# A change to a kernel

A Trainium2 kernel in raw Bass. Each change is traced through the code before it is run; then its result is given, and at the end why.

## The inputs

From the reference program:

~~~python
D_MODEL = 1024
BATCH = 1
SEQ = 1024
DEPTH = 2
DEC_BATCH = 8
DEC_SEQ = 4
PAST_LEN = 512
PAGE_SIZE = 128
HEAD_DIM = 128
N_MIXERS = 2
DIL_GROUPS = ((128, 1), (512, 4), (2048, 16))
N_GROUPS = len(DIL_GROUPS)
HEADS_PER_GROUP = 4
N_HEADS_A = N_GROUPS * HEADS_PER_GROUP
WIDTH_A_QKV = N_HEADS_A * HEAD_DIM
WIDTH_A_OUT = HEADS_PER_GROUP * HEAD_DIM
N_MEM = 256
MEM_HEADS = 4
WIDTH_MEM = MEM_HEADS * HEAD_DIM
N_HEADS_B = 8
WIDTH_B = N_HEADS_B * HEAD_DIM
CONV_W = 4
CHUNK = 64
BRANCH_A = WIDTH_A_OUT + WIDTH_MEM
BRANCH_B = WIDTH_B + WIDTH_MEM
IN_A = 3 * WIDTH_A_QKV + WIDTH_MEM + BRANCH_A
IN_B = 3 * WIDTH_B + 2 * N_HEADS_B + WIDTH_MEM + BRANCH_B
N_LAYERS_A = (DEPTH + 1) // 2
N_LAYERS_B = DEPTH // 2
N_BUCKETS = 32
MAX_EXACT = N_BUCKETS // 2
MAX_DIST = 2048
EPS = 1e-6
NEG = -1e30
SCALE = HEAD_DIM ** -0.5
kernel_name = 'dilated_swa_gated_delta_hybrid_step'
_drawn_inputs = setup_inputs
def setup_inputs(seed: int = 0) -> dict:
    key = jax.random.key(seed)
    ks = iter(jax.random.split(key, 32))
    def nrm(shape, scale):
        return jax.random.normal(next(ks), shape, jnp.float32) * scale
    def win(g):
        return (N_LAYERS_A, DEC_BATCH, min(DIL_GROUPS[g][0], PAST_LEN), HEADS_PER_GROUP, HEAD_DIM)
    mem_shape = (DEPTH, DEC_BATCH, N_MEM, MEM_HEADS, HEAD_DIM)
    dt = jnp.exp(jax.random.uniform(next(ks), (N_LAYERS_B, N_HEADS_B), jnp.float32,
                                    math.log(1e-3), math.log(1e-1)))
    return {
        'x_prompt': nrm((BATCH, SEQ, D_MODEL), 1.0),
        'x_sample': nrm((DEC_BATCH, DEC_SEQ, D_MODEL), 1.0),
        'cache_win_k0': nrm(win(0), 1.0),
        'cache_win_v0': nrm(win(0), 1.0),
        'cache_win_k1': nrm(win(1), 1.0),
        'cache_win_v1': nrm(win(1), 1.0),
        'cache_win_k2': nrm(win(2), 1.0),
        'cache_win_v2': nrm(win(2), 1.0),
        'state_conv': nrm((N_LAYERS_B, DEC_BATCH, CONV_W - 1, 3 * WIDTH_B), 1.0),
        'state_delta': nrm((N_LAYERS_B, DEC_BATCH, N_HEADS_B, HEAD_DIM, HEAD_DIM), 0.1),
        'cache_mem_k': nrm(mem_shape, 1.0),
        'cache_mem_v': nrm(mem_shape, 1.0),
        'mem_prompt': nrm((BATCH, N_MEM, D_MODEL), 1.0),
        'norm_w': 1.0 + nrm((DEPTH, D_MODEL), 0.02),
        'final_norm_w': 1.0 + nrm((D_MODEL,), 0.02),
        'rel_bias': nrm((N_BUCKETS, N_HEADS_A), 0.5),
        'w_in_a': nrm((N_LAYERS_A, D_MODEL, IN_A), D_MODEL ** -0.5),
        'w_out_a': nrm((N_LAYERS_A, BRANCH_A, D_MODEL), BRANCH_A ** -0.5),
        'w_in_b': nrm((N_LAYERS_B, D_MODEL, IN_B), D_MODEL ** -0.5),
        'conv_w': nrm((N_LAYERS_B, CONV_W, 3 * WIDTH_B), CONV_W ** -0.5),
        'a_log': jnp.log(jax.random.uniform(next(ks), (N_LAYERS_B, N_HEADS_B), jnp.float32, 1.0, 16.0)),
        'dt_bias': jnp.log(jnp.expm1(dt)),
        'o_norm_w': 1.0 + nrm((N_LAYERS_B, HEAD_DIM), 0.02),
        'w_out_b': nrm((N_LAYERS_B, BRANCH_B, D_MODEL), BRANCH_B ** -0.5),
        'w_mem_kv': nrm((DEPTH, D_MODEL, 2 * WIDTH_MEM), D_MODEL ** -0.5),
    }
def setup_inputs(seed=0):
    import zlib
    import numpy as np
    out = dict(_drawn_inputs(seed))
    spreads = {}
    factors = {}
    for name, (base, spread) in spreads.items():
        noise = np.random.default_rng([zlib.crc32(name.encode()), seed]).standard_normal(out[name].shape)
        drawn = base * np.exp(spread * noise) if base else spread * noise
        out[name] = jnp.asarray(drawn.astype(out[name].dtype))
    for name, factor in factors.items():
        out[name] = (out[name] * factor).astype(out[name].dtype)
    return out
~~~

## The kernel

This version passes the check below. Parts that the changes do not touch are left out, as marked.

~~~python
import itertools
import math
from contextlib import ExitStack
import numpy as np
import concourse.bass as bass
from concourse import mybir
from concourse.alu_op_type import AluOpType as ALU
F32 = mybir.dt.float32
ACT = mybir.ActivationFunctionType
AX = mybir.AxisListType.X
P = 128
D = 1024
KD = D // P
SEQ = 1024
NT = SEQ // P
NB, DT = 8, 4
# ... lines 17 to 23 left out
HB = 8
WB = HB * E
NMEM = 256
CW = 4
# ... lines 28 to 32 left out
PART = TOK // 3
# ... lines 34 to 36 left out
FIRST_LEVEL = 3
BASE = 1 << FIRST_LEVEL
# ... lines 39 to 51 left out
def shape_constants():
# ... lines 53 to 70 left out
    unit = j // DT == i // DT
    mats = [np.eye(P), j <= i, np.ones((P, P)),
# ... lines 73 to 84 left out
    mats = np.stack([np.asarray(m, np.float32) for m in mats], 1)
# ... lines 86 to 88 left out
(M_ID, M_CUM, M_ONE, M_GE, M_GT, M_LEV, M_BLOCK) = (0, 1, 2, 3, 4, 5, 7)
(M_SCUM, M_SONE, M_SGE, M_SGT, M_SBLK, M_HSEL) = range(M_BLOCK + 1, M_BLOCK + 7)
NMATS = M_HSEL + 1
# ... lines 92 to 94 left out
class Chain:
    def __init__(self, nc, eng, name):
        self.eng, self.sem, self.n = eng, nc.alloc_semaphore(name), 0
# ... lines 98 to 114 left out
def build(nc, ins, outs):
# ... lines 116 to 128 left out
    sb = nc.alloc_sbuf_tensor("arena", [P, size], F32)
# ... lines 130 to 140 left out
    mats = take(NMATS, P)
    mat = lambda m: mats[:, m, :]
# ... lines 143 to 184 left out
    qs, ks, vs = take(3, P), take(3, P), take(3, P)
# ... lines 186 to 200 left out
    def sem(name):
        phase_sems.append(nc.alloc_semaphore(name))
# ... lines 203 to 297 left out
    def tables_copied(pool):
        pool.wait_ge(tab_out, 32)
        pool.dma_start(toep, toep_rows.unsqueeze(1).to_broadcast([3 * H, P, 3 * P])).then_inc(tab_copied, 16)
    def sample_tables_in(pool):
        nc.gpsimd.memset(b2[:, :, :], NEG).then_inc(b2_set, 1)
        for h in range(H):
            pool.dma_start(bias_s[h * NS:(h + 1) * NS].rearrange("p g c -> p (g c)"),
                           sampb[h].unsqueeze(0).to_broadcast([NB, DT, 6 * P])).then_inc(tab_in, 16)
# ... lines 306 to 317 left out
    def _(sp):
        def x_load(n):
            sp.dma_start(xs[0:rows_in(n), n], load_in(n)).then_inc(x_in[n], 16)
        sp.dma_start(mats[:, 0:1, :], c_mats[:, 0:P].rearrange("p (m c) -> p m c", c=P)).then_inc(id_in, 16)
# ... lines 322 to 326 left out
        sp.dma_start(wb, norm_w[0].unsqueeze(0).to_broadcast([P, D])).then_inc(w_in, 16)
# ... lines 328 to 343 left out
        sp.dma_start(mats[:, 1:, :], c_mats[:, P:].rearrange("p (m c) -> p m c", c=P)).then_inc(mats_in, 16)
# ... lines 345 to 551 left out
    upper = brT[:, 8:12, :].rearrange("p a b -> p (a b)")
# ... lines 553 to 570 left out
    m1_ev, m1_tr, m1_tev = (sem(f"mem1_{n}") for n in ("read", "turned", "turned_read"))
# ... lines 572 to 580 left out
    unit = lambda s, u: 8 * s + u
    NPROD = 7
# ... lines 583 to 587 left out
    def segments():
        out, at_ = {}, FIRST_TASKS * PER_TASK
        for s in range(NSTAGE):
# ... lines 591 to 596 left out
            first, over = at_, 8 if more else 7
# ... lines 598 to 608 left out
    def ended(seg, late=None):
        lo, hi = SEG[seg]
        return [divmod(x // KH, NPROD) for x in range(lo, hi)
                if x % KH == KH - 1 and (late is None or (x >= lo + 4) == late)]
# ... lines 613 to 690 left out
    def _(pe):
        def product(t, i, k):
# ... lines 693 to 695 left out
            left, right = ring.slots[:, x, :, :], ring.slots[:, x + 1, :, :]
# ... lines 697 to 776 left out
        def turn_probs(s, u):
# ... lines 778 to 783 left out
            cs = (0, 1) if wide(g, u) else (1,)
            turn(e, [(c, pr[:, x % 2, c * P:(c + 1) * P]) for c in cs])
        def values(s, u):
            g, x, h = s % 4, unit(s, u), s // 4
            e = EBASE[g] + 56 * h + ENT[g] - (8 if g < 3 else 12) + u
            cs = (0, 1) if wide(g, u) else (1,)
            pe.wait_ge(t_read, e + 1)
            after(pe, o_read, x)
            for c in cs:
                w = pT[:, x % 2, c * P:(c + 1) * P]
                if g == 3:
                    m = nc.tensor.matmul(oB[:, 0:P], mv[:, c, h * E:(h + 1) * E], w,
                                         start=c == cs[0], stop=c == 1)
                else:
                    m = nc.tensor.matmul(oB[:, 0:P], w, vtok[:, kprev(g, u) if c == 0 else u, :],
                                         start=c == cs[0], stop=c == 1)
            m.then_inc(pv_done, 1)
# ... lines 801 to 872 left out
    def _(act):
# ... lines 874 to 909 left out
        def exps(s, u):
            g, x = s % 4, unit(s, u)
            c = 0 if wide(g, u) else P
            act.wait_ge(mx_done, x + 1)
            if g == 3:
                nm, l = stat[:, u:u + 1], stat[:, 8 + u:9 + u]
                after(act, p_norm, 8 * (s // 4) + u - 7)
            else:
                o = ow if g else og[0]
                nm, l = o[:, u, E:E + 1], o[:, u, E + 1:E + 2]
            nc.scalar.activation(pr[:, x % 2, c:256], sS[:, x % 2, c:256], ACT.Exp, bias=nm,
                                 accum_out=l).then_inc(p_done, 1)
        for t, i in ALL_FIRST:
            evacuate(t, i)
        for s in range(NSTAGE):
# ... lines 925 to 927 left out
            for u in range(8):
                for e in ended((s, "u", u), False):
                    evacuate(*e)
                if unit(s, u) >= 2:
                    act.wait_ge(pv_done, unit(s, u) - 1)
# ... lines 933 to 951 left out
    def _(dve):
# ... lines 953 to 986 left out
        def turned(e, dst, w=256, lo=0):
            dve.wait_ge(t_done, e + 1)
            nc.vector.tensor_copy(dst, tB[e % 2][:, lo:lo + w]).then_inc(t_read, 1)
# ... lines 990 to 1108 left out
    def _(pool):
        own = Chain(nc, pool, "pool_a")
        def weight_sums(pair, ns):
            x = (B0 + 2 * pair) % RING
            left, right = ring.slots[:, x, :, :], ring.slots[:, x + 1, :, :]
            before = NPROD * (2 * pair - 1)
# ... lines 1115 to 1217 left out
    (zz, qz, ktd, nsd, nev, std, ssr, smx, sexp, sn, ptv, vd, oc, ob) = (
        sem(f"wa_{n}") for n in ("zeroed", "queries_spread", "turned", "new_scores", "new_read", "scores", "scores_read",
# ... lines 1220 to 1241 left out
    def _(sp):
# ... lines 1243 to 1264 left out
        sp.dma_start(ad[:, 0, :], a_log.to_broadcast([P, HB])).then_inc(gate_in, 16)
        sp.dma_start(ad[:, 1, :], dt_bias.to_broadcast([P, HB])).then_inc(gate_in, 16)
# ... lines 1267 to 1271 left out
    def _(pool):
# ... lines 1273 to 1283 left out
        pool.dma_start(wb, norm_w[1].unsqueeze(0).to_broadcast([P, D])).then_inc(w_in, 16)
# ... lines 1285 to 1301 left out
    def _(pe):
# ... lines 1303 to 1332 left out
        def values(a, i):
            b = bank[BS if a else BV]
            j = NTL[0] + NTL[1] + nth[(a, i)]
            cache_in(j)
            if not i:
                pe.wait_ge(ptv, (6, 8)[a])
                pe.wait_ge(ssr, a + 1)
                if not a:
                    for g in range(3):
                        nc.tensor.matmul(b[:, 0:P], pn[g], vn[g], start=g == 0, stop=False)
            for h in range(H):
                x = nc.tensor.matmul(b[h * NS:(h + 1) * NS, 0:P], own_rows(a, i, h), tile_cols(j, h),
                                     start=a == 1 and i == 0, stop=i == NTL[a] - 1)
            x.then_inc(vd, 1)
# ... lines 1347 to 1369 left out
        def sums_turned(a):
            pe.wait_ge(oc, a + 1)
            nc.tensor.transpose(turn_bank(("sum", a, 0))[:, 0:P], osum, ident).then_inc(ktd, 1)
# ... lines 1373 to 1501 left out
    def _(dve):
# ... lines 1503 to 1569 left out
        def sums(a):
            w = turns[("sum", a, 0)]
            dve.wait_ge(vd, nth[(a, NTL[a] - 1)] + 1)
            if a:
                dve.wait_ge(ktd, turns[("sum", 0, 0)] + 1)
# ... lines 1575 to 1631 left out
    xpad = take(3, SEQ + CW - 1)
    xpad_s = take(3, NB * (CW - 1 + DT))
    qkvT = take(2, 3, SEQ)
    AT_at = at[0]
    AT, MT = (take(NT, P) for _ in range(2))
    LT = take(4, P)
    small_at = at[0]
    take(4, P)
# ... lines 1640 to 1651 stand in the diff
    conv_t = take(NS).rearrange("p (b t) -> p b t", t=DT)
    o_sb = take(NT, P)
    t1, r_sb, vn = take(2, P), take(2, P), take(2, P)
    S = take(2, P)
    S_of = lambda h, c: S3[(NT * h + c) % 3]
    cst = take(24, NB * (CW - 1))
    cwT = take(CW, 24)
    NG = 66
    beta, lbeta, g_, gc, gl, eg, egl, ekd = (take(NG) for _ in range(8))
    eglu = take(64)
    hd = take(2, 8, NT)
# ... lines 1663 to 1669 left out
    kdec = mkT[:, 0:H, :].rearrange("p a b -> p (a b)").rearrange("p (c e) -> p c e", e=P)
    vb = mv[:, 0:2, :].rearrange("p a b -> p (a b)").rearrange("p (c e) -> p c e", e=P)
# ... lines 1672 to 1680 left out
    gpd, gpr, gmm, gev, ge, gm2, cmm, cvi = (sem(f"gate_{n}") for n in (
        "parts", "parts_read", "mm", "read", "act", "sums", "conv_turned", "conv_in"))
    GR = ((0, 4), (4, 8))
    NPB = 9
    NWB = 5
    NG_ = 2 * HB
# ... lines 1687 to 1712 stand in the diff
                work.append((G - 2, "ot"))
            if G and s in RSLOT:
                work += [(G - 1, n) for n in r_names(G - 1, s)]
    work.append((NG_ - 1, "ot"))
    place, count, read_at = {}, {"act": 0, "dve": 0}, []
    for n, (g, name) in enumerate(work):
# ... lines 1719 to 1721 left out
        read_at.append((who, count[who]))
    (pd, pr_, wk, rd_act, rd_dve, cvd, sild, sqd, hdv, hda, exd, mt0, onm, sqo, fac, tails, sqrt_o, cstep, xzero,
     cvs, spread, base, tap) = (
        sem(f"b_{n}") for n in (
            "piece_done", "piece_read", "work_done", "work_read_act", "work_read_dve", "convolved", "silu_done",
            "squares_done", "head_dve", "head_act", "exps", "inverse_begun", "outputs_normed", "out_squares",
# ... lines 1728 to 1730 left out
    reads = {"act": rd_act, "dve": rd_dve}
    def left(eng, g, name):
        n = place[(g, name)]
        eng.wait_ge(wk, n + 1)
        return bank[3 + n % NWB]
    def readout(eng, g, name):
        who, v = read_at[place[(g, name)]]
        eng.wait_ge(reads[who], v)
    col = lambda c, h: slice(c * HB + h, c * HB + h + 1)
    hcols = lambda v, h: v[:, h:64:HB]
    RQ, RK, LK, NC_, KD_, BI, RW, SO = range(8)
    def sides(v, k, b):
        return v.rearrange("p c (r two w) -> p c r two w", two=2, w=1 << k)[:, :, :, b, :]
    def quarter(i):
        return slice(32 * i, 32 * i + 32)
# ... lines 1746 to 1749 left out
    def side(v, k, b):
        return v.rearrange("p (r two w) -> p r two w", two=2, w=1 << k)[:, :, b, :]
    PER_HEAD = NPB * KD
    IN_B = 12
    units = [(h, j, k) for h in range(HB) for j in range(NPB) for k in range(KD)]
    units += [(HB, j, k) for j in range(IN_B) for k in range(KD)]
    AHEAD = 24
    NORM_AT = 64
    slots = [[(1, 2)] * 4 + [(1, 1)] * 12] * (NG_ - 3) + [[(1, 2)] * 4 + [(0, 1)] * 8 + [(0, 0)] * 4]
    slots += [[(0, 1)] * 16, [(0, 2)] * 4 + [(0, 1)] * 12]
    slots += [[(int(s in RSLOT), 2 * int(s in RSLOT)) for s in SLOTS[:15]] + [(4, 12)]]
    starts = [PER_HEAD + AHEAD]
    for w in slots:
        starts.append(starts[-1] + sum(a + b for a, b in w))
    assert starts[-1] == len(units)
    def units_at(G, s, half=None):
        lo = starts[G] + sum(a + b for a, b in slots[G][:s])
        mid, hi = lo + slots[G][s][0], lo + sum(slots[G][s])
# ... lines 1768 to 1776 stand in the diff
    def _(sp):
        def state_away(h):
            readout(sp, 2 * h + 1, f"su{NT - 1}")
            sp.dma_start(p_delta[0, 0, h], S_of(h, NT)).then_inc(s_out, 16)
        for b in range(3 * HB):
# ... lines 1782 to 1794 left out
    def _(pe):
        def unit(h, j, k):
            i, part_ = PIECES[j] if h < HB else (j // 3, j % 3)
            b = 3 * h + i
            if k == 0:
                if part_ == 0:
                    ring.wait(pe, B1 + b)
                if h or j >= 2 * NEARLY:
                    pe.wait_ge(pr_, NPB * h + j - 2)
            m = nc.tensor.matmul(bank[j % 3][:, 0:PART], ring.slots[:, (B1 + b) % RING, k, :], part_in(k, part_),
                                 start=k == 0, stop=k == KD - 1)
            if k == KD - 1:
                m.then_inc(pd if part_ < 2 else ring.used, 1)
# ... lines 1808 to 1830 left out
        def gate_sums():
# ... lines 1832 to 1836 left out
            nc.tensor.matmul(bank[6][:, 66:130], mat(M_ONE), unit_g, start=True, stop=True).then_inc(gm2, 1)
# ... lines 1838 to 1851 left out
        def to_tiles(g, name, mms):
            o = bank_free(g, name)
            for c, (rows, l, r) in enumerate(mms):
                for i, p0 in enumerate(range(*rows, 32)):
                    m = nc.tensor.matmul(o[p0:p0 + 32, c * P // 2:(c + 1) * P // 2], l[:, 32 * i:32 * i + 32], r,
                                         start=True, stop=True)
            m.then_inc(wk, 1)
        def to_blocks(g, name, mms):
            o = bank_free(g, name)
            for i, lo, l, r in mms:
                m = nc.tensor.matmul(o[quarter(i), lo:lo + r.free_size()], l, r, start=True, stop=True)
            m.then_inc(wk, 1)
        def outputs(g):
            pe.wait_ge(onm, g + 1)
            to(g, "ot", [(o_sb[:, c, :], None) for c in range(*GR[g % 2])])
        def norms(g):
            pe.wait_ge(sqd, 2 * (g + 1))
            o = bank_free(g, "ss")
            for i, x in enumerate((qsq, ksq)):
                for c in range(4):
                    for p0 in range(0, P, 32):
                        m = nc.tensor.matmul(o[p0:p0 + 32, 4 * i + c:4 * i + c + 1], x[:, c, p0:p0 + 32],
                                             mats[:, M_ONE, 0:1], start=True, stop=True)
            m.then_inc(wk, 1)
        def chunk_step(g, s):
            (q, k_, v) = (qkvT[:, g // 2 % 2, i, :] for i in range(3))
            ch = lambda t: t[:, c * P:(c + 1) * P]
            cl, x = RSLOT[s]
            c = GR[g % 2][0] + cl
            if x == "a" and c:
                readout(pe, g if cl else g - 1, f"su{c - 1}")
                to(g, f"ks{c}", [(ch(k_), S_of(g // 2, c))])
                to(g, f"qs{c}", [(ch(q), S_of(g // 2, c))])
            elif x == "b":
                readout(pe, g, f"zt{LEVELS - 1}")
                if c:
                    readout(pe, g, f"ks{c}")
                to(g, f"tr{c}", [(MT[:, c, :], r_sb[:, c % 2, :] if c else vb[:, c, :])])
            elif x == "c":
# ... lines 1891 to 1912 stand in the diff
                if x == "x":
                    if k == FIRST_LEVEL:
                        pe.wait_ge(mt0, G + 1)
# ... lines 1916 to 1927 stand in the diff
                    if k < LEVELS - 2:
                        to_blocks(G, f"zz{k}", [(i, 16 * n, X[k][q, n, :], side(MTd[q, n, :], k, 1))
                                                for n, i, q, _ in over] +
                                  [(i, P // 2 + 16 * n, MTd[q, n, :], side(X[k][q, n, :], k, 0))
                                   for n, i, q, _ in over])
                    elif k < LEVELS - 1:
                        to_blocks(G, f"zz{k}", [(i, 32 * n, MTd[q, n, :], X[k][q, n, :]) if i % 2 else
                                                (i, 32 * n, X[k][o, n, :], MTd[o, n, :]) for n, i, q, o in over])
                    else:
                        to_tiles(G, f"zt{k}", [((0, P // 2), X_last[P // 2:P, n, :], MT[P // 2:P, c, P // 2:P])
                                               for n, c in enumerate(cs)])
        conv_turned()
        gate_parts()
        for u in units[NEARLY * KD:(NEARLY + 1) * KD]:
            unit(*u)
        gate_fold()
        for u in units[(NEARLY + 1) * KD:(NEARLY + 3) * KD]:
            unit(*u)
        gate_sums()
        for u in units[(NEARLY + 3) * KD:NORM_AT]:
# ... lines 1948 to 1954 stand in the diff
                if G < NG_:
                    matrix_step(G, s)
                if s == AT_SS and G + 1 < NG_:
                    norms(G + 1)
                if s == AT_OT and G > 1:
                    outputs(G - 2)
                for u in units_at(G, s, 0):
                    unit(*u)
                if G and s in RSLOT:
                    chunk_step(G - 1, s)
                for u in units_at(G, s, 1):
                    unit(*u)
        outputs(NG_ - 1)
    @block.scalar
    def _(act):
        def gate_piece(j):
# ... lines 1971 to 1975 left out
            if i == 2 and part_ == 0:
                act.wait_ge(cvd, 3 * NG_)
# ... lines 1978 to 1986 left out
        def piece(h, j):
            if h == HB:
                return gate_piece(j)
            i, part_ = PIECES[j]
            if part_ == 0 and h:
                act.wait_ge(cvd, 3 * (2 * h - 1) + i + 1)
                act.wait_ge(tails, 3 * (h - 1) + i + 1)
            if part_ < 2:
                early = not h and j < NEARLY
                if not early:
                    act.wait_ge(pd, 6 * h + j + 1 - NEARLY)
                nc.scalar.copy(xpad[:, i, 3 + part_ * PART:3 + (part_ + 1) * PART],
                               bank[EARLY + j if early else j % 3][:, 0:PART]).then_inc(pr_, 1)
            else:
                act.wait_ge(ring.used, B1 + 3 * h + i + 1)
                nc.scalar.copy(xpad[:, i, 3 + 2 * PART:3 + SEQ], bank[j % 3][:, 0:TAIL])
                nc.scalar.copy(xpad_s[:, i, :].rearrange("p (b w) -> p b w", w=7)[:, :, 3:7],
                               bank[j % 3][:, TAIL:PART].rearrange("p (b t) -> p b t", t=DT)).then_inc(pr_, 1)
        def silu(g, i):
            h, gr = g // 2, g % 2
            if gr:
                act.wait_ge(cvs, 3 * h + i + 1)
                nc.scalar.activation(sd[:, i, h * NS:(h + 1) * NS], sd[:, i, h * NS:(h + 1) * NS], ACT.Silu)
            act.wait_ge(cvd, 3 * g + i + 1)
            x = qkvT[:, h % 2, i, gr * 512:(gr + 1) * 512]
            nc.scalar.activation(x, x, ACT.Silu).then_inc(sild, 1)
# ... lines 2013 to 2021 left out
        def norm_logs(g):
            w = hd[:, g // 2 % 2, :, slice(*GR[g % 2])]
            act.wait_ge(hdv, 3 * g + 1)
# ... lines 2025 to 2029 left out
        def exps(G, name, buf, lo):
            readout(act, G, name)
            for n, c in enumerate(range(*GR[G % 2])):
                i = nc.scalar.activation(buf[:, lo + n, :], buf[:, lo + n, :], ACT.Exp,
                                         bias=hd[:, G // 2 % 2, BI, c:c + 1])
            i.then_inc(exd, 1)
        def chunk_step(g, s):
# ... lines 2037 to 2045 left out
            elif x == "c":
                if not cl:
                    act.wait_ge(hdv, 3 * g + 3)
# ... lines 2049 to 2051 left out
        for j in range(NEARLY):
            piece(0, j)
# ... lines 2054 to 2062 left out
        for j in range(NEARLY, 4):
            piece(0, j)
        act.wait_ge(gev, 3)
        nc.scalar.activation(beta, lbeta, ACT.Exp)
# ... lines 2067 to 2069 left out
        nc.scalar.activation(ekd, ekd, ACT.Exp).then_inc(ge, 1)
        silu(0, 0)
        silu(0, 1)
        for j in range(4, NPB):
            piece(0, j)
        act.wait_ge(ge, 3)
# ... lines 2076 to 2092 stand in the diff
                    if G + 1 < NG_:
                        norm_roots(G + 1)
                if G and s in RSLOT:
                    chunk_step(G - 1, s)
                if G == NG_ and s == 15:
                    out_roots(NG_ - 1)
                for u in ended(units_at(G, s)):
# ... lines 2100 to 2105 stand in the diff
                    first_tap(G + 2, TAP_AT[s])
    @block.vector
    def _(dve):
        own = Chain(nc, dve, "b_dve")
        stepped = [0]
        def conv(g, i, w):
            h, gr = g // 2, g % 2
            if w == 1 and g > 1:
                dve.wait_ge(tap, 3 * (g - 2) + i + 1)
            elif w:
                after(dve, cstep, stepped[0])
            else:
                dve.wait_ge(pr_, NPB * h + (2 * i + 2 if gr == 0 else 7 + i))
            cw = cwT[:, w, i * HB + h:i * HB + h + 1]
            src = xpad[:, i, gr * 512 + w:gr * 512 + w + 512]
            dst = qkvT[:, h % 2, i, gr * 512:(gr + 1) * 512]
            if w == 0:
                x = nc.vector.tensor_scalar(dst, src, cw, None, ALU.mult)
            else:
                x = nc.vector.scalar_tensor_tensor(out=dst, in0=src, scalar=cw, in1=dst, op0=ALU.mult, op1=ALU.add)
            if w == CW - 1:
                x.then_inc(cvd, 1)
            else:
                stepped[0] += 1
                x.then_inc(cstep, 1)
        wide4 = lambda v: v.unsqueeze(1).to_broadcast([P, 4, P])
        bk = lambda b: b[:, :].rearrange("p (c i) -> p c i", i=P)
        group = lambda g: (g // 2, slice(*GR[g % 2]))
        def norm_inverses(g):
            h, cs = group(g)
            w = hd[:, h % 2, RQ:RQ + 2, cs]
            readout(dve, g, "ss")
            nc.vector.reciprocal(w, w).then_inc(hdv, 1)
        def factors(g):
            h, cs = group(g)
            w = hd[:, h % 2, :, cs]
            both_of = lambda v: v[:, :, h:64:HB][:, :, cs]
            dve.wait_ge(hda, g + 1)
            dve.wait_ge(hdv, 3 * g + 1)
            nc.vector.tensor_tensor(w[:, BI:RW + 1, :], w[:, LK:LK + 1, :].to_broadcast([P, 2, 4]), both_of(to_logs),
                                    ALU.add).then_inc(hdv, 1)
            nc.vector.tensor_tensor(w[:, NC_:KD_ + 1, :], w[:, RK:RK + 1, :].to_broadcast([P, 2, 4]),
                                    both_of(to_roots), ALU.mult)
            nc.vector.tensor_scalar(w[:, RQ, :], w[:, RQ, :], SCALE, None, ALU.mult).then_inc(hdv, 1)
        def head_terms():
# ... lines 2151 to 2153 left out
            own(nc.vector.scalar_tensor_tensor(out=to_roots[:, 0, :], in0=beta[:, 0:64], scalar=-1.0, in1=eg[:, 0:64],
                                               op0=ALU.mult, op1=ALU.mult))
        def out_factors(g):
            h, cs = group(g)
            w = hd[:, h % 2, :, cs]
            dve.wait_ge(sqrt_o, g + 1)
            own(nc.vector.reciprocal(w[:, SO, :], w[:, SO, :]))
            nc.vector.tensor_tensor(w[:, SO, :], w[:, SO, :], w[:, RQ, :], ALU.mult).then_inc(fac, 1)
        def outputs(g):
# ... lines 2163 to 2195 stand in the diff
                b = left(dve, G, level_name(k, x))
                if x == "x" and k < LEVELS - 2:
                    if not G:
                        dve.wait_ge(xzero, k - FIRST_LEVEL + 2)
                    m = side(mats[:, M_BLOCK, 32 * (k - 1):32 * k], k, 0)
                    nc.vector.tensor_tensor(sides(X[k], k, 0),
                                            b[:, 0:64].rearrange("p (c r w) -> p c r w", c=4, w=1 << k),
                                            m.unsqueeze(1).to_broadcast([P, 4] + list(m.shape[1:])),
                                            ALU.mult).then_inc(rd_dve, 1)
                elif x == "x" and k < LEVELS - 1:
                    nc.vector.tensor_copy(flat(X[k]), b[:, 0:P]).then_inc(rd_dve, 1)
                elif x == "x":
                    nc.vector.tensor_copy(X_last[hi:P, :, :],
                                          b[hi:P, 0:256].rearrange("p (c w) -> p c w", c=4)).then_inc(rd_dve, 1)
                elif k < LEVELS - 2:
                    nc.vector.tensor_tensor(both(k), both(k),
                                            b[:, 0:P].rearrange("p (t r w) -> p t r w", t=2, w=1 << k),
                                            ALU.subtract).then_inc(rd_dve, 1)
                elif k < LEVELS - 1:
                    dve.wait_ge(spread, G + 1)
                    for i, v in ((1, M_half[quarter(1), :, quarter(0)]), (2, MT[quarter(2), cs, quarter(3)]),
                                 (0, MT[quarter(0), cs, quarter(1)])):
                        z = nc.vector.tensor_scalar(v, b[quarter(i), 0:P].rearrange("p (c e) -> p c e", c=4),
                                                    -1.0, None, ALU.mult)
                    z.then_inc(rd_dve, 1)
                else:
                    nc.vector.tensor_scalar(MT[0:hi, cs, hi:P], b[0:hi, 0:256].rearrange("p (c w) -> p c w", c=4),
                                            -1.0, None, ALU.mult).then_inc(rd_dve, 1)
        NBS = 5 + 2 * (BASE - 1)
        def base_rows(G):
            dve.wait_ge(base, NBS * G + 4)
# ... lines 2227 to 2237 stand in the diff
            nc.vector.tensor_tensor(t, rows_, m[:, :, :, j:j + 1].to_broadcast([P, 4, NBASE, j]), ALU.mult).then_inc(base, 1)
            dve.wait_ge(base, done + 1)
            nc.vector.tensor_tensor(m[:, :, :, 0:j], m[:, :, :, 0:j], t, ALU.subtract).then_inc(base, 1)
        def base_turned(G):
            dve.wait_ge(base, NBS * (G + 1))
            nc.vector.transpose(flat(MTd), flat(Md)).then_inc(mt0, 1)
        def chunk_step(g, s):
            h, w = g // 2, hd[:, g // 2 % 2]
            cl, x = RSLOT[s]
            c = GR[g % 2][0] + cl
            if x == "a" and c:
                b = left(dve, g, f"ks{c}")
                nc.vector.scalar_tensor_tensor(out=r_sb[:, c % 2, :], in0=b[:, 0:P], scalar=w[:, NC_, c:c + 1],
                                               in1=vb[:, c, :], op0=ALU.mult, op1=ALU.add).then_inc(rd_dve, 1)
            elif x == "c":
                b = left(dve, g, f"av{c}")
                if c:
                    readout(dve, g, f"qs{c}")
                    nc.vector.tensor_tensor(o_sb[:, c, :], b[:, 0:P], t1[:, c % 2, :], ALU.add).then_inc(rd_dve, 1)
                else:
                    nc.vector.tensor_copy(o_sb[:, c, :], b[:, 0:P]).then_inc(rd_dve, 1)
                b = left(dve, g, f"su{c}")
                if c:
                    if c == 2 and h:
                        dve.wait_ge(s_out, 16 * h)
                    nc.vector.scalar_tensor_tensor(out=S_of(h, c + 1), in0=S_of(h, c),
                                                   scalar=egl[:, col(c, h)], in1=b[:, 0:P], op0=ALU.mult,
                                                   op1=ALU.add).then_inc(rd_dve, 1)
                else:
                    nc.vector.tensor_copy(S_of(h, 1), b[:, 0:P]).then_inc(rd_dve, 1)
# ... lines 2268 to 2280 left out
        def gates():
# ... lines 2282 to 2286 left out
            own(nc.vector.tensor_tensor(y[:, :, HB:2 * HB], yb[:, :, HB:2 * HB],
                                        ad[:, 1, :].unsqueeze(1).to_broadcast([P, 9, HB]), ALU.add))
# ... lines 2289 to 2294 left out
            own(nc.vector.tensor_tensor(gt[5][:, :, HB:2 * HB], gt[5][:, :, HB:2 * HB],
                                        ad[:, 0, :].unsqueeze(1).to_broadcast([P, 9, HB]), ALU.mult))
            own(nc.vector.tensor_scalar(gt[5][:, :, 0:HB], gt[5][:, :, 0:HB], -1.0, None, ALU.mult))
            for src, dst in ((0, lbeta), (HB, g_)):
                own(nc.vector.tensor_copy(dst[:, 0:64].rearrange("p (n h) -> p n h", h=HB),
                                          gt[5][:, 0:NT, src:src + HB]))
                own(nc.vector.tensor_tensor(sel[:, 0:2, :], gt[5][:, NT, src:src + HB].rearrange("p (a b) -> p a b", b=H),
                                            mats[:, M_HSEL, 0:H].unsqueeze(1).to_broadcast([P, 2, H]), ALU.mult))
                own(nc.vector.reduce_sum(dst[:, 64:66], sel[:, 0:2, :], axis=AX))
            for t in range(2):
                i = nc.vector.tensor_scalar(unit_g[:, 32 * t:32 * t + 32], mats[:, M_HSEL, 32:64],
                                            g_[:, 64 + t:65 + t], None, ALU.mult)
            i.then_inc(gev, 1)
        def gate_sums_read():
            dve.wait_ge(gm2, 1)
            own(nc.vector.tensor_copy(gc, bank[5][:, 0:66]))
            own(nc.vector.tensor_copy(gl, bank[6][:, 0:66]))
            own(nc.vector.tensor_copy(eglu, bank[6][:, 66:130]))
            nc.vector.tensor_tensor(ekd, gl, gc, ALU.subtract).then_inc(gev, 1)
# ... lines 2314 to 2330 stand in the diff
                    matrix_step(G, s)
                if s == AT_OT and G > 1:
                    outputs(G - 2)
                if G and s in RSLOT:
                    chunk_step(G - 1, s)
                if s == AT_INV:
                    if G > 1:
                        out_factors(G - 2)
                    if G + 1 < NG_:
# ... lines 2340 to 2353 stand in the diff
        outputs(NG_ - 1)
    @block.gpsimd
    def _(pool):
        own = Chain(nc, pool, "b_pool")
        def prefix(h, i):
            own(nc.gpsimd.tensor_copy(xpad_s[:, i, :].rearrange("p (b w) -> p b w", w=7)[:, :, 0:3],
                                      cst[:, i * HB + h, :].rearrange("p (b w) -> p b w", w=3)))
        def samples(h, i):
# ... lines 2362 to 2368 left out
            for w in range(1, CW):
                own(nc.gpsimd.tensor_scalar(conv_t, xs[:, :, w:w + DT], cwT[:, w, b:b + 1], None, ALU.mult))
                x = nc.gpsimd.tensor_tensor(ds, ds, conv_t, ALU.add)
                if w < CW - 1:
# ... lines 2373 to 2379 left out
        def squares(g, i):
            cs = slice(GR[g % 2][0] * P, GR[g % 2][1] * P)
# ... lines 2382 to 2386 left out
        def scale_outputs(g):
            cs = slice(*GR[g % 2])
# ... lines 2389 to 2399 left out
        nc.gpsimd.memset(xpad[:, :, 0:CW - 1], 0.0).then_inc(xzero, 1)
# ... lines 2401 to 2412 left out
        for G in range(NG_ + 1):
# ... lines 2414 to 2467 left out
    def _(pe):
        def piece(j):
            b, part_ = j // 3, j % 3
            if part_ == 0:
                ring.wait(pe, B2 + b)
            pe.wait_ge(pr_ if j < IN_B + 3 else pr2d, j - 2 + NPB * HB if j < IN_B + 3 else j - 2 - IN_B)
            for k in range(KD):
                m = nc.tensor.matmul(bank[part_][:, 0:PART], ring.slots[:, (B2 + b) % RING, k, :],
                                     part_in(k, part_), start=k == 0, stop=k == KD - 1)
            m.then_inc(p2 if part_ < 2 else ring.used, 1)
# ... lines 2478 to 2483 left out
        def values(x):
            s = x // 8
            pe.wait_ge(tr2, x + 1)
            after(pe, or2, x)
            for c in range(2):
                m = nc.tensor.matmul(bank[7][:, 0:P], mv[:, 2 + c, s * E:(s + 1) * E], pT2[:, x % 2, c * P:(c + 1) * P],
                                     start=c == 0, stop=c == 1)
            m.then_inc(pv2, 1)
# ... lines 2492 to 2524 left out
    def _(act):
        def piece(j):
# ... lines 2527 to 2533 left out
            cs = slice(part_ * PART, part_ * PART + n)
# ... lines 2535 to 2567 left out
    def _(dve):
# ... lines 2569 to 2579 left out
        def turned(s, u):
            x = 8 * s + u
            dve.wait_ge(tn2, x + 1)
            nc.vector.tensor_copy(pT2[:, x % 2, :], bank[5 + x % 2][:, 0:256]).then_inc(tr2, 1)
# ... lines 2584 to 2649 left out
    LTs, ATs, Ms, Xs, rs, vns, os_, t1s, KSr = (take(2, P) for _ in range(9))
# ... lines 2651 to 2682 left out
    (zz, zd, qz, qd, ktd, std, ssr, smx, sexp, sn, ptv, vd, oc, ob) = (
        sem(f"wb_{n}") for n in ("zeroed", "deltas_zeroed", "queries_spread", "deltas_spread", "turned", "scores", "scores_read", "max",
# ... lines 2685 to 2760 left out
    def _(pool):
# ... lines 2762 to 2772 left out
        pool.dma_start(wb, final_w.unsqueeze(0).to_broadcast([P, D])).then_inc(w_in, 16)
# ... lines 2774 to 2791 left out
    def _(pe):
# ... lines 2793 to 2899 left out
        def unit(u):
# ... lines 2901 to 2943 left out
        def sample_step(t):
# ... lines 2945 to 2959 left out
            elif kind == "sum":
                pe.wait_ge(oc, 1)
                nc.tensor.transpose(turn_bank(("sum", 0))[:, 0:P], osum, ident).then_inc(ktd, 1)
# ... lines 2963 to 3247 left out
~~~

## The check

Each version is built for the chip and then run in the instruction-level simulator with its race detector on. The run must end, and the outputs must be finite and agree with the reference within bounds. A version can fail by a data race, a semaphore race, a deadlock, NaN or inf, wrong values, a read of memory that it has not written, or a refusal by the build. The simulator fills memory that was never written with NaN and refuses most reads of bytes that still belong to an earlier tile.

## Change 1, to the kernel above

~~~diff
--- before.py
+++ after.py
@@ -1640,12 +1640,13 @@
     MTd, Md = (sb[:, small_at + o:small_at + o + P].rearrange("p (c e) -> p c e", e=32) for o in (0, P + 16))
     X = {k: upper[:, P * (k - 1):P * k].rearrange("p (c e) -> p c e", e=32) for k in range(FIRST_LEVEL, LEVELS - 1)}
     NBASE = 32 // BASE
-    picked = upper[:, 0:P].rearrange("p (c j b) -> p c j b", j=BASE, b=NBASE)
+    picked = upper[:, 0:4 * (BASE - 1) * NBASE].rearrange("p (c j b) -> p c j b", c=4, b=NBASE)
     below = upper[:, P:2 * P].rearrange("p (a x) -> p a x", x=BASE)
     qsq, ksq = (upper[:, 640 + 512 * i:1152 + 512 * i].rearrange("p (c e) -> p c e", e=P) for i in range(2))
     M_half = upper[:, 1664:1920].rearrange("p (c e) -> p c e", e=P // 2)
     X_last = upper[:, 1920:2176].rearrange("p (c e) -> p c e", e=P // 2)
-    spread_rows = upper[:, 2176:2176 + 4 * BASE * 32]
+    spread_rows = upper[:, 2176:2176 + 4 * (BASE - 1) * 32]
+    LTs = [LT, upper[:, 3072:3584].rearrange("p (c e) -> p c e", e=P)]
     to_logs, to_roots = (v.rearrange("p (t n) -> p t n", t=2)
                          for v in (upper[:, 3584:3584 + 128], sb[:, small_at + 384:small_at + 512]))
     junk_s, junk_p = take(P), take(1)
@@ -1687,26 +1688,33 @@
     RSLOT = {0: (0, "a"), 1: (0, "b"), 2: (0, "c"), 4: (1, "a"), 5: (1, "b"), 6: (1, "c"),
              8: (2, "a"), 9: (2, "b"), 10: (2, "c"), 12: (3, "a"), 13: (3, "b"), 14: (3, "c")}
     SLOTS = range(16)
-    PREP = {0: ("rl", "ra"), 1: ("kk", "qk"), 10: ("kt",), 11: ("vt",)}
-    LEVEL_SLOTS = {(3, "x"): 6, (3, "z"): 7, (4, "x"): 8, (4, "z"): 9, (5, "x"): 12, (5, "z"): 13, (6, "x"): 14, (6, "z"): 15}
-    BASE_STEPS = {2: 2, 3: 2, 4: 2, 5: 1}
-    BASE_END = max(BASE_STEPS)
-    AT_SS, AT_ROOTS, AT_INV, AT_LOGS, AT_FACTORS, AT_OT = 3, 4, 5, 6, 7, 9
+    PREP = {6: ("kt",), 9: ("ra", "rl"), 11: ("qk", "kk"), 15: ("vt",)}
+    NEXT = ("rl", "kk")
+    LEVEL_SLOTS = {(3, "x"): 4, (3, "z"): 5, (4, "x"): 6, (4, "z"): 7, (5, "x"): 10, (5, "z"): 12, (6, "x"): 13, (6, "z"): 14}
+    AT_ROWS = 13
+    STEPS_BEFORE = {14: 1, 15: 1}
+    STEPS = {0: 1, 1: 2, 2: 1, 3: 1}
+    EARLY_STEPS = sum(STEPS_BEFORE.values())
+    AT_EXPS = 9
+    AT_SS, AT_ROOTS, AT_INV, AT_LOGS, AT_FACTORS, AT_OT = 3, 4, 5, 6, 7, 8
     level_in = {s: level for level, s in LEVEL_SLOTS.items()}
     def level_name(k, x):
         return f"x{k}" if x == "x" else f"zz{k}" if k < LEVELS - 1 else f"zt{k}"
-    def p_names(s):
-        return PREP.get(s, ()) + ((level_name(*level_in[s]),) if s in level_in else ())
+    def p_names(G, s):
+        names = [(G + (n in NEXT), n) for n in PREP.get(s, ())]
+        if s in level_in:
+            names.append((G, level_name(*level_in[s])))
+        return [(g, n) for g, n in names if g < NG_]
     def r_names(g, s):
         cl, x = RSLOT[s]
         c = GR[g % 2][0] + cl
         return {"a": (f"ks{c}", f"qs{c}") if c else (), "b": (f"tr{c}",), "c": (f"av{c}", f"su{c}")}[x]
     reader_of = lambda n: "act" if n == "ss" or n[:2] in ("qs", "tr") else "dve"
-    work = [(0, "ss")]
+    work = [(0, "ss"), (0, "rl"), (0, "kk")]
     for G in range(NG_ + 1):
         for s in SLOTS:
             if G < NG_:
-                work += [(G, n) for n in p_names(s)]
+                work += p_names(G, s)
             if s == AT_SS and G + 1 < NG_:
                 work.append((G + 1, "ss"))
             if s == AT_OT and G > 1:
@@ -1768,9 +1776,9 @@
         return units[lo if half != 1 else mid:mid if half == 0 else hi]
     def ended(us):
         return [(h, j) for h, j, k in us if k == KD - 1]
-    TAP_AT = {3: 0, 8: 1, 11: 2}
-    conv_at = {4: (0, 1), 5: (0, 2), 7: (0, 3), 9: (1, 1), 11: (1, 2), 12: (1, 3), 13: (2, 1), 14: (2, 2), 15: (2, 3)}
-    silu_at = {7: 0, 12: 1, 15: 2}
+    TAP_AT = {0: 0, 4: 1, 11: 2}
+    conv_at = {1: (0, 1), 3: (0, 2), 4: (0, 3), 5: (1, 1), 7: (1, 2), 8: (1, 3), 12: (2, 1), 14: (2, 2), 15: (2, 3)}
+    silu_at = {12: 0, 13: 1}
     layer_b = ExitStack()
     block = layer_b.enter_context(nc.Block())
     @block.sync
@@ -1891,22 +1899,29 @@
                 readout(pe, g, f"tr{c}")
                 to(g, f"av{c}", [(AT[:, c, :], vn[:, c % 2, :])])
                 to(g, f"su{c}", [(kdec[:, c, :], vn[:, c % 2, :])])
-        def matrix_step(G, s):
+        def turned(G, name):
             h, cs = G // 2, range(*GR[G % 2])
             q, k_, v = (qkvT[:, h % 2, i, :] for i in range(3))
             ch = lambda t, c: t[:, c * P:(c + 1) * P]
-            if s == 0:
+            if name == "rl":
                 pe.wait_ge(hdv, 3 * G + 2)
                 to(G, "rl", [(hd[:, h % 2, RW, c:c + 1].to_broadcast([P, P]), None) for c in cs])
+            elif name == "ra":
                 to(G, "ra", [(gc[:, col(c, h)].to_broadcast([P, P]), None) for c in cs])
-            elif s == 1:
+            elif name == "kk":
                 pe.wait_ge(sild, 3 * (G + 1))
                 to(G, "kk", [(ch(k_, c), ch(k_, c)) for c in cs])
+            elif name == "qk":
                 to(G, "qk", [(ch(k_, c), ch(q, c)) for c in cs])
-            if "kt" in PREP.get(s, ()):
+            elif name == "kt":
                 to(G, "kt", [(ch(k_, c), None) for c in cs])
-            if "vt" in PREP.get(s, ()):
+            elif name == "vt":
                 to(G, "vt", [(ch(v, c), None) for c in cs])
+        def matrix_step(G, s):
+            cs, lt = range(*GR[G % 2]), LTs[G % 2]
+            for g, name in p_names(G, s):
+                if name in PREP.get(s, ()):
+                    turned(g, name)
             if s in level_in:
                 k, x = level_in[s]
                 over = [(n, i, quarter(i), quarter(i ^ 1)) for n in range(4) for i in range(4)]
@@ -1916,12 +1931,12 @@
                     else:
                         readout(pe, G, f"zz{k - 1}")
                     if k < LEVELS - 2:
-                        to_blocks(G, f"x{k}", [(i, 16 * n, LT[q, n, q], side(Md[q, n, :], k, 0))
+                        to_blocks(G, f"x{k}", [(i, 16 * n, lt[q, n, q], side(Md[q, n, :], k, 0))
                                                for n, i, q, _ in over])
                     elif k < LEVELS - 1:
-                        to_blocks(G, f"x{k}", [(i, 32 * n, LT[o, n, q], Md[o, n, :]) for n, i, q, o in over])
+                        to_blocks(G, f"x{k}", [(i, 32 * n, lt[o, n, q], Md[o, n, :]) for n, i, q, o in over])
                     else:
-                        to_tiles(G, f"x{k}", [((P // 2, P), LT[0:P // 2, n, P // 2:P], M_half[0:P // 2, n, :])
+                        to_tiles(G, f"x{k}", [((P // 2, P), lt[0:P // 2, n, P // 2:P], M_half[0:P // 2, n, :])
                                               for n in range(4)])
                 else:
                     readout(pe, G, f"x{k}")
@@ -1948,7 +1963,13 @@
             unit(*u)
         pe.wait_ge(gev, 3)
         norms(0)
-        for u in units[NORM_AT:PER_HEAD + AHEAD]:
+        for u in units[NORM_AT:PER_HEAD + KD]:
+            unit(*u)
+        turned(0, "rl")
+        for u in units[PER_HEAD + KD:PER_HEAD + 2 * KD]:
+            unit(*u)
+        turned(0, "kk")
+        for u in units[PER_HEAD + 2 * KD:PER_HEAD + AHEAD]:
             unit(*u)
         for G in range(NG_ + 1):
             for s in SLOTS:
@@ -2076,17 +2097,21 @@
         norm_roots(0)
         norm_logs(0)
         silu(0, 2)
-        for i in range(3):
-            silu(1, i)
-        for u in ended(units[PER_HEAD:PER_HEAD + AHEAD]):
-            piece(*u)
+        first, second, third = ended(units[PER_HEAD:PER_HEAD + AHEAD])
+        piece(*first)
+        silu(1, 0)
+        exps(0, "rl", LT, 0)
+        piece(*second)
+        silu(1, 1)
+        silu(1, 2)
+        piece(*third)
         for G in range(NG_ + 1):
             for s in SLOTS:
                 if G < NG_:
-                    if s == 0:
-                        exps(G, "rl", LT, 0)
-                    elif s == 1:
+                    if s == AT_EXPS:
                         exps(G, "ra", AT, GR[G % 2][0])
+                        if G + 1 < NG_:
+                            exps(G + 1, "rl", LTs[(G + 1) % 2], 0)
                 if s == AT_ROOTS:
                     if G > 1:
                         out_roots(G - 2)
@@ -2100,6 +2125,8 @@
                     piece(*u)
                 if s == AT_LOGS and G + 1 < NG_:
                     norm_logs(G + 1)
+                if 0 < G < NG_ - 1 and s == 0:
+                    silu(G + 1, 2)
                 if G + 2 < NG_ and s in silu_at:
                     silu(G + 2, silu_at[s])
                 if G + 2 < NG_ and s in TAP_AT:
@@ -2163,33 +2190,40 @@
             b = left(dve, g, "ot")
             nc.vector.tensor_scalar(brT[:, g // 2, g % 2 * 512:(g % 2 + 1) * 512], b[:, :], onw, None,
                                     ALU.mult).then_inc(rd_dve, 1)
+        def turned(G, name):
+            h, cs = group(G)
+            lt, factors_of = LTs[G % 2], hd[:, h % 2]
+            b = left(dve, G, name)
+            if name == "rl":
+                nc.vector.tensor_tensor(lt, bk(b), wide4(mat(M_GT)), ALU.add).then_inc(rd_dve, 1)
+            elif name == "ra":
+                nc.vector.tensor_tensor(AT[:, cs, :], bk(b), wide4(mat(M_GE)), ALU.add).then_inc(rd_dve, 1)
+            elif name == "kk":
+                dve.wait_ge(exd, 2 * G + 1)
+                nc.vector.tensor_tensor(lt, lt, bk(b), ALU.mult).then_inc(rd_dve, 1)
+            elif name == "qk":
+                dve.wait_ge(exd, 2 * G + 2)
+                nc.vector.tensor_tensor(AT[:, cs, :], AT[:, cs, :], bk(b), ALU.mult).then_inc(rd_dve, 1)
+            elif name == "kt":
+                dve.wait_ge(hdv, 3 * G + 3)
+                nc.vector.tensor_tensor(kdec[:, cs, :], bk(b), factors_of[:, KD_, cs].unsqueeze(2)
+                                        .to_broadcast([P, 4, P]), ALU.mult).then_inc(rd_dve, 1)
+            elif name == "vt":
+                nc.vector.tensor_tensor(vb[:, cs, :], bk(b), hcols(beta, h)[:, cs].unsqueeze(2)
+                                        .to_broadcast([P, 4, P]), ALU.mult).then_inc(rd_dve, 1)
+        def choose_blocks(G):
+            readout(dve, G, "kk")
+            for i in range(4):
+                q = quarter(i)
+                nc.vector.tensor_tensor(picked[q].rearrange("p c j b -> p c b j"),
+                                        LTs[G % 2][q, :, q].rearrange("p c (b j) -> p c b j", j=BASE)[:, :, :, 1:],
+                                        mats[q, M_HSEL, 4:4 + NBASE].unsqueeze(1).unsqueeze(3)
+                                        .to_broadcast([32, 4, NBASE, BASE - 1]), ALU.mult).then_inc(base, 1)
         def matrix_step(G, s):
             h, cs = group(G)
-            w = hd[:, h % 2]
-            if s == 0:
-                for name, buf, m in (("rl", LT[:, :, :], M_GT), ("ra", AT[:, cs, :], M_GE)):
-                    b = left(dve, G, name)
-                    nc.vector.tensor_tensor(buf, bk(b), wide4(mat(m)), ALU.add).then_inc(rd_dve, 1)
-            elif s == 1:
-                for t, (name, buf) in enumerate((("kk", LT[:, :, :]), ("qk", AT[:, cs, :]))):
-                    dve.wait_ge(exd, 2 * G + t + 1)
-                    b = left(dve, G, name)
-                    nc.vector.tensor_tensor(buf, buf, bk(b), ALU.mult).then_inc(rd_dve, 1)
-                    if t == 0:
-                        readout(dve, G, "kk")
-                        for i in range(4):
-                            q = quarter(i)
-                            nc.vector.tensor_tensor(picked[q].rearrange("p c j b -> p c b j"),
-                                                    LT[q, :, q].rearrange("p c (b j) -> p c b j", j=BASE),
-                                                    mats[q, M_HSEL, 4:4 + NBASE].unsqueeze(1).unsqueeze(3)
-                                                    .to_broadcast([32, 4, NBASE, BASE]), ALU.mult).then_inc(base, 1)
-            for name, buf, f in (("kt", kdec, w[:, KD_, cs]), ("vt", vb, hcols(beta, h)[:, cs])):
+            for g, name in p_names(G, s):
                 if name in PREP.get(s, ()):
-                    b = left(dve, G, name)
-                    if name == "kt":
-                        dve.wait_ge(hdv, 3 * G + 3)
-                    nc.vector.tensor_tensor(buf[:, cs, :], bk(b), f.unsqueeze(2).to_broadcast([P, 4, P]),
-                                            ALU.mult).then_inc(rd_dve, 1)
+                    turned(g, name)
             if s in level_in:
                 k, x = level_in[s]
                 hi = P // 2
@@ -2227,11 +2261,11 @@
             nc.vector.tensor_copy(Md, mats[:, M_HSEL, 64:96].unsqueeze(1).to_broadcast([P, 4, 32]))
             nc.vector.transpose(spread_rows.rearrange("p (a b e) -> p a b e", b=NBASE, e=BASE),
                                 picked.rearrange("p c j b -> p (c j) b").unsqueeze(3)
-                                .to_broadcast([P, 4 * BASE, NBASE, BASE])).then_inc(base, 1)
+                                .to_broadcast([P, 4 * (BASE - 1), NBASE, BASE])).then_inc(base, 1)
         def base_step(G, n):
             j = BASE - 1 - n
             done = NBS * G + 5 + 2 * n
-            rows_ = spread_rows.rearrange("p (c j b e) -> p c j b e", c=4, j=BASE, b=NBASE)[:, :, j, :, 0:j]
+            rows_ = spread_rows.rearrange("p (c j b e) -> p c j b e", c=4, b=NBASE, e=BASE)[:, :, j - 1, :, 0:j]
             m = Md.rearrange("p c (b e) -> p c b e", e=BASE)
             t = below.rearrange("p (c b) x -> p c b x", c=4)[:, :, :, 0:j]
             dve.wait_ge(base, done)
@@ -2314,17 +2348,27 @@
         gate_rows_read()
         gates()
         dve.wait_ge(xzero, 1)
-        for g in range(2):
-            for i in range(3):
-                for w in range(CW):
-                    conv(g, i, w)
-                if (g, i) == (0, 0):
-                    gate_sums_read()
-                if (g, i) == (0, 2):
-                    norm_inverses(0)
+        for i in range(3):
+            for w in range(CW):
+                conv(0, i, w)
+            if not i:
+                gate_sums_read()
+        norm_inverses(0)
+        for w in range(CW):
+            conv(1, 0, w)
         dve.wait_ge(ge, 3)
         head_terms()
         factors(0)
+        turned(0, "rl")
+        for w in range(CW):
+            conv(1, 1, w)
+        turned(0, "kk")
+        choose_blocks(0)
+        for w in range(CW):
+            conv(1, 2, w)
+        base_rows(0)
+        for n in range(EARLY_STEPS):
+            base_step(0, n)
         for G in range(NG_ + 1):
             for s in SLOTS:
                 if G < NG_:
@@ -2340,14 +2384,21 @@
                         norm_inverses(G + 1)
                 if s == AT_FACTORS and G + 1 < NG_:
                     factors(G + 1)
-                if G < NG_ and s in BASE_STEPS:
-                    before = sum(n for t, n in BASE_STEPS.items() if t < s)
-                    if not before:
-                        base_rows(G)
-                    for n in range(before, before + BASE_STEPS[s]):
+                if G < NG_ and s in STEPS:
+                    first = EARLY_STEPS + sum(n for t, n in STEPS.items() if t < s)
+                    for n in range(first, first + STEPS[s]):
                         base_step(G, n)
-                    if s == BASE_END:
+                    if first + STEPS[s] == BASE - 1:
                         base_turned(G)
+                if G + 1 < NG_:
+                    if s == AT_ROWS - 2:
+                        choose_blocks(G + 1)
+                    elif s == AT_ROWS:
+                        base_rows(G + 1)
+                    elif s in STEPS_BEFORE:
+                        first = sum(n for t, n in STEPS_BEFORE.items() if t < s)
+                        for n in range(first, first + STEPS_BEFORE[s]):
+                            base_step(G + 1, n)
                 if G + 2 < NG_ and s in conv_at:
                     conv(G + 2, *conv_at[s])
         out_factors(NG_ - 1)
~~~

### Trace

1. Hunks in order.
 - Scratch: `picked` becomes 4·7·4 = 112 columns, `spread_rows` ends at 2176+896 = 3072, and new `LTs[1]` is 3072:3584.
 - Schedule: `PREP` moves kt to 6, ra/rl to 9, qk/kk to 11 and vt to 15. Levels now sit at 4,5,6,7,10,12,13,14. rl and kk are made one group ahead. `work` starts ss, rl, kk.
 - `TAP_AT`, `conv_at` and `silu_at` are moved.
 - PE: `turned` is split out, levels read `lt`, and rl/kk of group 0 enter the prologue.
 - ACT: the prologue is interleaved, the exps sit at slot 9, and `silu(G+1, 2)` sits at slot 0.
 - DVE: `turned` and `choose_blocks` are added, the base rows lose row 0, the prologue is reordered, and base steps are split over two groups.

2. Scratch. Is any range shared by two live names? X[3..5] covers 256:640, `below` 128:256, qsq/ksq 640:1664, M_half and X_last 1664:2176, spread rows 2176:3072, LTs[1] 3072:3584, to_logs from 3584. These are disjoint. Lines 1663-1680 are partly left out, so further names there stay open.

3. Row 0 removal. `base_step` uses j = 7 down to 1 and index j-1 = 6..0. `picked` takes columns 1: of each block, so index j-1 holds row j. `base` counts 4+1+14 = 19 = `NBS`. For G=0: 4 after choosing, 5 after rows, then the first step waits 5 and ends at 7; the last ends at 19, which `base_turned` waits for. Steps: 2 early plus 1+2+1+1 = 5 makes 7.

4. `exd`. The prologue rl gives 1; at slot 9 of G, ra gives 2G+2 and the next rl 2G+3. DVE waits 2G+1 for kk and 2G+2 for qk. At G=0, 1 and 2; at G=1, 3 and 4. In the last group no rl is made and none is waited for. Counts agree.

5. `sild`. Prologue silus give 6. G=0 slots 12, 13 give 7, 8, and G=1 slot 0 gives 9. kk(1) at G=0 slot 11 needs 6; kk(2) at G=1 slot 11 needs 9. The wait `cvd` 9 is met by `conv(2, 2, 3)` at G=0 slot 15. For the last group, `G < NG_ - 1` admits G=14, which gives silu(15, 2).

6. Prologue cycle? PE runs piece (1,0), then rl (`hdv` 2), piece (1,1), kk, piece (1,2). ACT runs piece (1,0), which waits `cvd` 4; DVE does `conv(1, 0, ...)` before `head_terms`. ACT then needs rl read by DVE, available after `factors(0)`. DVE kk needs `exd` 1, produced before `silu(1, 1)`. `silu(1, 2)` needs `cvd` 6, done after DVE kk, whose PE producer needs only `pr_` 8 and `sild` 3. No cycle appears in printed lines; Pool's `tails` order is left out.

7. LT and Md lifetimes. LTs of a parity is rewritten at slot 9 of the next group, after x6 at slot 13 of its own group was read. Md is rewritten by `base_rows(G + 1)` at slot 13. PE's last direct read is x5 at slot 10, completed before DVE's `left` for x5. The spread copy is covered by `dve.wait_ge(spread, G + 1)` at slot 12. MTd is rewritten at slot 3 of the next group, after zt6.

8. Consumers of the prepared tiles in `chunk_step(G - 1, s)`. AT, kdec, MT and vb are written by DVE and read by PE. The only wait covering all of them for c=0 is `readout(pe, g, f"zt{LEVELS - 1}")`, a threshold on `rd_dve` at zt6. qk is at slot 11, kt at 6 and zt6 at 14, so the threshold covers AT and kdec. Does it cover vt? Before, vt was slot 11 and zt6 slot 15, so yes. Now vt is slot 15 and zt6 slot 14: DVE's increment for vt comes after the threshold value.

9. Look for another wait before tr0, g=0. Work after slot 11 of G=0 is: zz5 (slot 12), x6 (13), zt6 (14), vt (15). In G=1, slot 0 has no `PREP`, no level, and `x == "a" and c` is false for c=0. Slot 1 then emits tr0 with `vb[:, c, :]` as moving operand, guarded by zt6 only; `if c` skips ks. The bank's former user is five entries back: vt, zt6, x6, zz5, kk(1). Waiting for kk(1) gives nothing about vt. The bodies of `bank_free` and `to` are left out, but `NWB = 5` and `3 + n % NWB` require no more than that.

10. Could the projection units supply order? Units begin at 96 and a group takes 12+24 = 36. Phase 1 starts at 132; slot 0 takes 132-134 and slot 1's first half takes 135. All lie in piece (1,7), started at unit 128 before phase 1, with `pr_` 9+7-2 = 14. Piece (1,4) on ACT rests on `cvd` 6, the prologue's conv(1,2), far before vt. The ACT wait on slot 15's conv is in `silu(2, 2)` at G=1 slot 0, which no earlier PE wait reaches. For odd g the chunk is c=4, and `readout(pe, g, "ks4")` lies after vt in DVE's order, so that case closes.

11. A middle even group, g=2, phase 3. Work before tr0 is tr7, zt6, av7, su7, vt. The fifth back is tr7, whose reader is ACT. Again vt is uncovered. PE's own transpose for vt in slot 15 precedes tr0, but the write of vb is DVE's evacuation of that bank, on a different engine. The Trainium skill's overview says engines run in parallel and synchronize only through semaphores, so nothing holds PE back.

12. Weighing. Scratch, counters and the prologue close as far as printed. The uncovered access is PE's read of `vb[:, 0, :]` in tr0 against DVE's vt write in the preceding slot 15, on every even group, first at g=0. It is missing order in the program, so a race detector should report it whatever the timing. Wrong or stale values would only follow from it. The forecast is a data race.

Verdict before the run: it fails with a data race (chance of passing: 5 in 100).

### Result

The version failed with a data race.

~~~text
RaceCondition: Single-core race (core 0)
WRITE(arena) without proper synchronization with prior op READ(arena) which is PE instruction #3777, but this WRITE is only synchronized with PE instructions through #3770.
Prior Instruction I-10815 :  PE Matmult wait:S[b_work_read_dve]>=12 out=[dt.float32@bank6_set:[[512, 128], [1, 128]]] in=[dt.float32@arena_set+29056:[[53200, 128], [1, 128]], dt.float32@arena_set+44019:[[53200, 128], [1, 128]]] start_tensor_calc=True stop_tensor_calc=True tile_size=(128, 128) tile_position=(0, 0)  update:S[b_work_done]++1
Current Instruction I-17079 : DVE TensorTensor wait:S[b_work_done]>=18 out=[dt.float32@arena_set+29056:[[53200, 128], [1, 512]]] in=[dt.float32@bank5_set:[[512, 128], [1, 512]], dt.float32@arena_set+48948:[[53200, 128], [8, 4], [0, 128]]] op=AluOpType.mult  update:S[b_work_read_dve]++1
~~~

## Trying a fix

Steps 8 and 9: the prior READ is tr0, entry 18 on bank6, waiting for kk(1)'s count 12; the WRITE is vt, entry 17, waiting for 18. PE needs vt's count. DVE's ks4 read of vb has the same gap in group 15, with no base steps following.

~~~diff
--- before.py
+++ after.py
@@ -1892,5 +1892,5 @@
                 to(g, f"qs{c}", [(ch(q), S_of(g // 2, c))])
             elif x == "b":
-                readout(pe, g, f"zt{LEVELS - 1}")
+                readout(pe, g, "vt")
                 if c:
                     readout(pe, g, f"ks{c}")
@@ -2281,4 +2281,5 @@
             c = GR[g % 2][0] + cl
             if x == "a" and c:
+                readout(dve, g, "vt")
                 b = left(dve, g, f"ks{c}")
                 nc.vector.scalar_tensor_tensor(out=r_sb[:, c % 2, :], in0=b[:, 0:P], scalar=w[:, NC_, c:c + 1],
~~~

The count for vt is one or more above zt6's on the same `rd_dve`, so one PE wait covers MT, AT, kdec and vb. DVE's own wait orders ks4's read behind vt. Both waits name work issued a slot or more earlier, so no cycle is added. What remains is a fault in later groups or in left-out lines, such as a hidden user of the columns of `LTs[1]` or Pool's order. Chance of passing: 77 in 100.

The patched version passed the check.

The run bears out both waits together: the build, the race check and the values pass, while the patched version was not run on a chip. The PE wait cures the reported fault and gives up the illegal overlap of `tr0` with the `vt` evacuation. No version was run with the PE wait alone, so the check has not shown that the DVE wait for `ks4` is needed; in groups before 15 the base steps already supply that order.

## Why change 1 failed

The rule is in the Trainium skill's overview: engines synchronize only through semaphores, so PE could multiply stale `vb` on a chip. The passing kernel had `vt` at slot 11 and `zt6` at slot 15, so a wait for the `zt6` count on `rd_dve` also covered the earlier `vt` write. Slots 15 and 14 reverse that order and leave nothing for `tr0` with c = 0.

The trace in hindsight. Steps 8 and 9 decided it: the `zt6` threshold precedes `vt`, and the fifth entry back is `kk(1)`. Step 10's unit count also holds: two units in slot 15, three in slot 0 and one in slot 1 stand between the last `vt` transpose, #3770, and `tr0`, #3777.

Step 10 is incomplete: "that case closes" holds for PE's `tr4`, but DVE's own read of `vb[:, 4, :]` in `ks4` was not tested. In group 15 no base step or conv stands between it and the `vt` write, and the failing version's one wait there, in `left` for `ks4`, counts PE's work and not the `vt` write; the patched version also waits for the `vt` count. Steps 2, 6 and 9 leaned on left-out lines and said so. Step 7 did so without saying it: the lines that make the `spread` copy are not printed. The pass of the patched version supports the scratch, `exd`, `base` and prologue counts in the simulator.

To carry over. When a schedule change moves a producer past the event whose semaphore threshold covered it implicitly, recount that threshold for every reader of the buffer, including readers on the producer's own engine.
